# A change to a kernel

A Trainium2 kernel in Tile. Each change is traced through the code before it is run; then its result is given, and at the end why.

## The inputs

From the reference program:

~~~python
D_MODEL = 2048
BATCH = 1
SEQ = 256
DEPTH = 1
D_RNN = 2048
RNN_BLOCKS = 16
RNN_BLOCK_W = D_RNN // RNN_BLOCKS
CONV_W = 4
LRU_C = 8.0
HEAD_DIM = 128
HEADS_PER_GROUP = 8
DILATED_GROUPS = ((128, 1), (512, 4), (2048, 16))
N_GROUPS = len(DILATED_GROUPS)
N_ATTN_HEADS = N_GROUPS * HEADS_PER_GROUP
D_QKV = N_ATTN_HEADS * HEAD_DIM
D_ATTN_OUT = HEADS_PER_GROUP * HEAD_DIM
ATTN_BLOCK = 128
ROPE_THETA = 500000.0
ROT_DIM = HEAD_DIM // 4
NORM_EPS = 1e-6
SPLIT_SIZES = (D_RNN, D_RNN, D_QKV, D_QKV, D_QKV, D_ATTN_OUT, D_MODEL, D_MODEL)
D_IN_TOTAL = 2 * D_RNN + 3 * D_QKV + D_ATTN_OUT + 2 * D_MODEL
kernel_name = "hybrid_rglru_dilated_attn_block"
_drawn_inputs = setup_inputs
def setup_inputs(seed: int = 0) -> dict:
    key = jax.random.key(seed)
    ks = jax.random.split(key, 16)
    f32 = jnp.float32
    nrm = lambda k, shape, scale: jax.random.normal(k, shape, f32) * scale
    u = jax.random.uniform(ks[8], (DEPTH, D_RNN), f32, 0.9, 0.999)
    s = u ** (1.0 / LRU_C)
    lru_lambda = jnp.log(s) - jnp.log1p(-s)
    return {
        "x": jax.random.normal(ks[0], (BATCH, SEQ, D_MODEL), f32),
        "ln_pre_g": 1.0 + nrm(ks[1], (DEPTH, D_MODEL), 0.02),
        "w_in": nrm(ks[2], (DEPTH, D_MODEL, D_IN_TOTAL), D_MODEL ** -0.5),
        "conv_w": nrm(ks[3], (DEPTH, CONV_W, D_RNN), CONV_W ** -0.5),
        "conv_b": nrm(ks[4], (DEPTH, D_RNN), 0.02),
        "w_rg": nrm(ks[5], (DEPTH, RNN_BLOCKS, RNN_BLOCK_W, RNN_BLOCK_W), RNN_BLOCK_W ** -0.5),
        "b_rg": nrm(ks[6], (DEPTH, D_RNN), 0.02),
        "w_ig": nrm(ks[7], (DEPTH, RNN_BLOCKS, RNN_BLOCK_W, RNN_BLOCK_W), RNN_BLOCK_W ** -0.5),
        "b_ig": nrm(ks[9], (DEPTH, D_RNN), 0.02),
        "lru_lambda": lru_lambda,
        "w_rnn_out": nrm(ks[10], (DEPTH, D_RNN, D_MODEL), D_RNN ** -0.5),
        "w_attn_out": nrm(ks[11], (DEPTH, D_ATTN_OUT, D_MODEL), D_ATTN_OUT ** -0.5),
        "w_o": nrm(ks[12], (DEPTH, D_MODEL, D_MODEL), D_MODEL ** -0.5),
        "ln_post_g": 1.0 + nrm(ks[13], (DEPTH, D_MODEL), 0.02),
    }
def setup_inputs(seed=0):
    import zlib
    import numpy as np
    out = dict(_drawn_inputs(seed))
    spreads = {}
    factors = {'b_rg': 8.0, 'b_ig': 8.0, 'ln_post_g': 3.925}
    for name, (base, spread) in spreads.items():
        noise = np.random.default_rng([zlib.crc32(name.encode()), seed]).standard_normal(out[name].shape)
        drawn = base * np.exp(spread * noise) if base else spread * noise
        out[name] = __import__('jax').numpy.asarray(drawn.astype(out[name].dtype))
    for name, factor in factors.items():
        out[name] = (out[name] * factor).astype(out[name].dtype)
    return out
~~~

## The kernel

This version passes the check below. Lines that stand in the diff are not repeated here, as marked.

~~~python
import math
from contextlib import ExitStack
import concourse.bass as bass
import concourse.tile as tile
from concourse import mybir
from concourse._compat import with_exitstack
F32 = mybir.dt.float32
F32R = mybir.dt.float32r
AF = mybir.ActivationFunctionType
ALU = mybir.AluOpType
AX = mybir.AxisListType
P = 128
D = 2048
S = 256
NK = D // P
GRP = 512
HD = 128
NH = 8
NG = 3
ROT = 32
EPS = 1e-6
SCALE = HD ** -0.5
OFF_RX = 0
OFF_RG = 2048
OFF_Q = 4096
OFF_K = OFF_Q + 3072
OFF_V = OFF_K + 3072
OFF_AG = OFF_V + 3072
OFF_GR = OFF_AG + 1024
OFF_GA = OFF_GR + 2048
CW, CB, BR, BI, LAM, GP = 0, 4, 5, 6, 7, 8
NPAR = 9
# ... lines 33 to 39 stand in the diff
                                          mybir.EngineType.Pool}))
    const = ctx.enter_context(tc.tile_pool(name="const", bufs=1))
    big = ctx.enter_context(tc.tile_pool(name="big", bufs=1))
    raw = ctx.enter_context(tc.tile_pool(name="raw", bufs=3))
    spl = ctx.enter_context(tc.tile_pool(name="spl", bufs=4))
    work = ctx.enter_context(tc.tile_pool(name="work", bufs=2))
    ps_acc = ctx.enter_context(tc.tile_pool(name="ps_acc", bufs=2, space=bass.MemoryType.PSUM))
    ps_aux = ctx.enter_context(tc.tile_pool(name="ps_aux", bufs=4, space=bass.MemoryType.PSUM))
# ... lines 48 to 57 stand in the diff
        for t in range(2):
            nc.vector.transpose(tr[:, t].rearrange("p e n -> p (e n)"), srcs[t])
        d4 = dst.rearrange("p (t b n) -> p t b n", t=2, b=4)
        for b in range(4):
            yield 1.0
            for e in range(4):
                nc.sync.dma_start(d4[e * 32:(e + 1) * 32, :, b, :], tr[b * 32:(b + 1) * 32, :, e, :])
    def split_turned(t, name):
        h, l = bigt(f"{name}h", F32R), bigt(f"{name}l", F32R)
        src, h4, l4 = (a.rearrange(f"p ({o}) -> p u c i", u=8, c=4, i=32)
# ... lines 68 to 73 stand in the diff
    def tick():
        now[0] += 1
        heavy = True
        for job in list(jobs):
            if job[0] <= now[0] and (heavy or job[2]):
                heavy = heavy and job[2]
                step(job)
    def step(job):
        try:
            d = next(job[1])
            job[2] = isinstance(d, float)
            job[0] = now[0] + int(d)
        except StopIteration:
            jobs.remove(job)
    def spawn(gen):
        job = [now[0], gen, False]
        jobs.append(job)
        step(job)
    def finish_jobs():
        while jobs:
            tick()
    ones = const.tile([P, P], F32, name="ones")
    nc.gpsimd.memset(ones, 1.0)
    first = const.tile([P, 1], F32, name="first")
    nc.scalar.activation(first, ones[:, 0:1], AF.Copy)
    warm = ps_aux.tile([P, GRP], F32, name="warm", tag="aux")
    for _ in range(WARM):
# ... lines 101 to 107 stand in the diff
            nc.sync.dma_start(par_sb, par)
# ... lines 109 to 129 stand in the diff
            c0 = g * 1024 + half * GRP
            plan += [(w_in, OFF_Q + c0, NK, f"q{g}{half}"), (w_in, OFF_K + c0, NK, f"k{g}{half}")]
        plan += [(w_in, OFF_V + g * 1024 + half * GRP, NK, f"v{g}{half}") for g in range(NG)]
        plan.append((w_in, OFF_AG + half * GRP, NK, f"ag{half}"))
    plan += [(w_in, OFF_GA + j * GRP, NK, f"ga{j}") for j in range(4)]
    for j in range(4):
        plan += [(w_in, OFF_RX + j * GRP, NK, f"rx{j}"), (w_in, OFF_RG + j * GRP, NK, f"rg{j}")]
        if j < 2:
            plan += [(w_attn_out, jj * GRP, 8, f"ao{jj}") for jj in (2 * j, 2 * j + 1)]
        elif j == 2:
            plan.append((w_in, OFF_GR, NK, "gr0"))
    plan += [(w_in, OFF_GR + j * GRP, NK, f"gr{j}") for j in range(1, 4)]
    plan += [(w_rnn_out, j * GRP, NK, f"ro{j}") for j in range(4)]
    plan += [(w_o, j * GRP, range(3), f"o{j}") for j in range(2)] + [(w_o, j * GRP, [3], f"o{j}") for j in range(2)]
    plan += [(w_o, j * GRP, NK, f"o{j}") for j in range(2, 4)]
    def raw_stream():
        first = True
        for w, col0, nk, tag in plan:
            for kq in range(nk // 4) if isinstance(nk, int) else nk:
                t = raw.tile([P, 4, GRP], F32, name=f"raw_{tag}_{kq}", tag="raw")
                n = 4 if not first else 1 if kq == 0 else 2
                xs = load_x(kq, n) if first else iter(())
                for k0 in range(0, 4, n):
                    if n > 1:
                        next(xs, None)
                    r0 = (kq * 4 + k0) * P
                    nc.sync.dma_start(t[:, k0:k0 + n, :], w[r0:r0 + n * P, col0:col0 + GRP]
                                      .rearrange("(k p) n -> p k n", p=P))
                    if n == 1:
                        next(xs)
                yield tag, kq * 4, n, t, xs
            first = False
    def weight_stream():
        raws, queue = raw_stream(), []
        while True:
            while len(queue) < 3:
                r = next(raws, None)
                if r is None:
                    break
                queue.append(r)
            if not queue:
                return
            tag, kk0, n, t, xs = queue[0]
            for k in range(0, 4, 2):
                h = spl.tile([P, 2, GRP], F32R, name=f"wh_{tag}_{kk0 + k}", tag="wh")
                l = spl.tile([P, 2, GRP], F32R, name=f"wl_{tag}_{kk0 + k}", tag="wl")
                m = min(n, 2)
                for i in range(0, 2, m):
                    if m == 2:
                        next(xs, None)
                    src = t[:, k + i:k + i + m, :]
                    nc.scalar.activation(h[:, i:i + m, :], src, AF.Copy)
                    nc.vector.tensor_tensor(l[:, i:i + m, :], src, h[:, i:i + m, :].bitcast(F32), op=ALU.subtract)
                    if m == 1:
                        next(xs)
                if k == 2:
                    queue.pop(0)
                    for r in raws:
                        queue.append(r)
                        break
                yield tag, kk0 + k, [(h[:, kk, :], l[:, kk, :]) for kk in range(2)]
    stream = weight_stream()
    ready = []
    def next_pair(tag):
        while len(ready) <= AHEAD:
            p = next(stream, None)
            if p is None:
                break
            ready.append(p)
        p = ready.pop(0)
        assert p[0] == tag
        return p[1], p[2]
    def mm_tok(acc, t, k, lh, ll, wh, wl, nk):
        ts = slice(t * P, (t + 1) * P)
        acc = acc[t] if isinstance(acc, list) else acc[:, t, :]
# ... lines 205 to 211 stand in the diff
            k0, pair = next_pair(tag)
# ... lines 213 to 256 stand in the diff
        lam = par_sb[:, LAM, :]
        e, z, z2, acc = (sp[:, i, :] for i in range(4))
        yield 3
        nc.vector.tensor_scalar(z, lam, -1.0, None, op0=ALU.mult)
        nc.vector.tensor_tensor(z, z, lam, op=ALU.max)
        nc.scalar.activation(e, z, AF.Exp, scale=-1.0)
        yield 1
        nc.vector.tensor_scalar(z, e, 2.0, None, op0=ALU.add)
        nc.vector.reciprocal(z, z)
        nc.vector.tensor_tensor(z, z, e, op=ALU.mult)
        nc.vector.tensor_tensor(z2, z, z, op=ALU.mult)
        nc.vector.tensor_scalar(acc, z2, 1.0 / 19, 1.0 / 17, op0=ALU.mult, op1=ALU.add)
        for n in (15, 13, 11, 9, 7, 5, 3, 1):
            nc.vector.tensor_tensor(acc, acc, z2, op=ALU.mult)
            nc.vector.tensor_scalar(acc, acc, 1.0 / n, None, op0=ALU.add)
            if n % 4 == 3:
                yield 2
        nc.vector.tensor_tensor(acc, acc, z, op=ALU.mult)
# ... lines 275 to 284 stand in the diff
        for i, w in enumerate((w_rg, w_ig)):
            nc.sync.dma_start(gw[:, i * 512:(i + 1) * 512].rearrange("p (n d) -> p n d", d=P),
# ... lines 287 to 303 stand in the diff
        yield 1
        xch, xcl = split(xc, f"xc{j}")
        yield 2
        rt, it = bigt(f"rt{j}"), bigt(f"it{j}")
        for c in range(4):
            if c:
                yield 1
            n = j * 4 + c
            cs = slice(c * S, (c + 1) * S)
            pg = ps_aux.tile([P, 2, S], F32, name=f"pg{n}", tag="aux")
            for i in range(2):
                ws = slice((i * 4 + c) * P, (i * 4 + c + 1) * P)
                nc.tensor.matmul(pg[:, i, :], gwh[:, ws], xch[:, cs], start=(i == 0), stop=False, skip_group_check=True)
                nc.tensor.matmul(pg[:, i, :], gwh[:, ws], xcl[:, cs], start=False, stop=False, skip_group_check=True)
# ... lines 318 to 324 stand in the diff
            if c == 2:
                yield 2
            n = j * 4 + c
# ... lines 328 to 334 stand in the diff
        nc.scalar.activation(th, th, AF.Sqrt, scale=-1.0)
        yield 2
        nc.vector.tensor_tensor(it, it, th, op=ALU.mult)
        yield 1
        h = bigt(f"h{j}")
        hsv[j] = h
        for c in range(4):
            cs = slice(c * S, (c + 1) * S)
# ... lines 343 to 363 stand in the diff
    qkv = {}
    def qk_group(kind, g, half, acc):
        tr = bigt(f"{kind}T{g}{half}")
        hf = ROT // 2
        rs = []
        for t in range(2):
            if t:
                yield 1
            r = work.tile([P, 4, 4, 32], F32, name=f"{kind}r{g}{half}{t}", tag="rope")
            nc.scalar.activation(r.rearrange("p e h j -> p h e j"), acc[:, t, :].rearrange("p (h e j) -> p h e j", h=4, e=4),
                                 AF.Copy, scale=rstd[:, t:t + 1])
            m = work.tile([P, 2, 4, ROT], F32, name=f"{kind}m{g}{half}{t}", tag="ropem")
            rot = r[:, 0]
            cosb = trig_sb[:, t, 0, :].unsqueeze(1).to_broadcast([P, 4, ROT])
            nc.vector.tensor_tensor(m[:, 0], rot, cosb, op=ALU.mult)
            for o in range(2):
                sn = trig_sb[:, t, 1, o * hf:(o + 1) * hf].unsqueeze(1).to_broadcast([P, 4, hf])
                nc.vector.tensor_tensor(m[:, 1, :, o * hf:(o + 1) * hf], rot[:, :, (1 - o) * hf:(2 - o) * hf], sn,
                                        op=ALU.mult)
            nc.vector.tensor_tensor(rot, m[:, 0], m[:, 1], op=ALU.add)
            rs.append(r.rearrange("p e h j -> p (e h j)"))
        yield from turn(tr, rs, f"{kind}{g}{half}")
        yield 5
        if g == 0:
# ... lines 388 to 394 stand in the diff
    def v_group(g, half, acc):
        v = bigt(f"v{g}{half}")
        v4 = v.rearrange("p (t h d) -> p t h d", t=2, d=HD)
        for t in range(2):
            nc.scalar.activation(v4[:, t].rearrange("p h d -> p (h d)"), acc[:, t, :], AF.Copy,
                                 scale=rstd[:, t:t + 1])
        qkv["v", g, half] = v4
    sgate = {}
    def attn_gate(half, acc):
        z = bigt(f"agz{half}")
        sg = bigt(f"ags{half}")
        z3, s3 = (a.rearrange("p (t n) -> p t n", n=GRP) for a in (z, sg))
        for t in range(2):
            nc.scalar.activation(z3[:, t], acc[:, t, :], AF.Copy, scale=rstd[:, t:t + 1])
            nc.scalar.activation(s3[:, t], acc[:, t, :], AF.Sigmoid, scale=rstd[:, t:t + 1])
        nc.vector.tensor_tensor(z, z, sg, op=ALU.mult)
        sgate[half] = z3
    prob, rden = {}, {}
    def scores(half, hh):
        h = half * 4 + hh
        while ("k", 2, half) not in qkv or ("q", 2, half) not in qkv:
            yield 1
        rden[h] = const.tile([P, 2, 4], F32, name=f"rd{h}")
        (qh, ql), (kh, kl) = qkv["q", 0, half], qkv["k", 0, half]
        exs = []
        for t in range(2):
            if t:
                yield 1
            ts = slice(t * P, (t + 1) * P)
            st = rden[h][:, t]
            ss = ps_aux.tile([P, GRP], F32, name=f"ss{h}{t}", tag="aux")
            nc.tensor.matmul(ss[:, :S], qh[:, hh, ts], kh[:, hh, :], start=True, stop=False)
            nc.tensor.matmul(ss[:, :S], qh[:, hh, ts], kl[:, hh, :], start=False, stop=False)
            nc.tensor.matmul(ss[:, :S], ql[:, hh, ts], kh[:, hh, :], start=False, stop=True)
            for g in (1, 2):
                nc.tensor.matmul(ss[:, (g + 1) * P:(g + 2) * P], qkv["q", g, half][:, hh, ts],
                                 qkv["k", g, half][:, t, :, hh, :], start=True, stop=True)
            sm = work.tile([P, GRP], F32, name=f"sm{h}{t}", tag="sm")
            nc.vector.tensor_tensor_reduce(out=sm, in0=ss, in1=mask_sb[:, t], scale=1.0, scalar=-3e38, op0=ALU.add,
                                           op1=ALU.max, accum_out=st[:, 0:1])
            nc.vector.tensor_scalar(st[:, 1:2], st[:, 0:1], -SCALE, None, op0=ALU.mult)
            ex = work.tile([P, GRP], F32, name=f"ex{h}{t}", tag="ex")
            nc.scalar.activation(ex.rearrange("p (e c j) -> p c e j", e=4, c=4),
                                 sm.rearrange("p (c e j) -> p c e j", c=4, e=4),
                                 AF.Exp, bias=st[:, 1:2], scale=SCALE, accum_out=st[:, 2:3])
            exs.append(ex)
        yield 1
        nc.vector.reciprocal(rden[h][:, :, 3:4], rden[h][:, :, 2:3])
        pt = bigt(f"pt{h}")
        yield from turn(pt, exs, f"p{h}")
# ... lines 445 to 452 stand in the diff
        h = half * 4 + hh
        if hh == 0:
            og[half] = [work.tile([P, 4, 4, 32], F32, name=f"og{half}{t}", tag="og") for t in range(2)]
        oo = ps_aux.tile([P, GRP], F32, name=f"oo{h}", tag="aux")
        for t in range(2):
            ts = slice(t * P, (t + 1) * P)
            for c, (g, kt) in enumerate(((0, 0), (0, 1), (1, t), (2, t))):
                nc.tensor.matmul(oo[:, ts], prob[h][:, t, c, :], qkv["v", g, half][:, kt, hh, :],
                                 start=(c == 0 and t == 0), stop=(c == 3), skip_group_check=True)
        for t in range(2):
            ts = slice(t * P, (t + 1) * P)
            nc.vector.scalar_tensor_tensor(og[half][t][:, :, hh, :], oo[:, ts].rearrange("p (e j) -> p e j", e=4),
                                           rden[h][:, t, 3:4],
                                           sgate[half][:, t, hh * HD:(hh + 1) * HD].rearrange("p (e j) -> p e j", e=4),
                                           op0=ALU.mult, op1=ALU.mult)
        if hh == 3:
            yield 1
# ... lines 470 to 476 stand in the diff
        yield n
        yield from gen
    for half in range(2):
        for g in range(NG):
            if half == 0 and g == 0:
                spawn(norm_stats("q", proj_tok(xh, xl, NK, "q00")))
                nc.sync.dma_start(trig_sb, trig)
                nc.sync.dma_start(mask_sb, masks)
                spawn(qk_group("k", g, half, proj_tok(xh, xl, NK, "k00")))
            else:
                spawn(qk_group("q", g, half, proj_tok(xh, xl, NK, f"q{g}{half}")))
# ... lines 488 to 507 stand in the diff
        for t in range(2):
            nc.vector.tensor_tensor(ya[j][:, t], acc[:, t, :], ya[j][:, t], op=ALU.mult)
# ... lines 510 to 517 stand in the diff
        elif j == 2:
            gr.append(gate(0, "gr"))
    for j in range(1, 4):
        gr.append(gate(j, "gr"))
    finish_jobs()
    mh, ml = {}, {}
    def merge(j, acc):
        m3, mt, ms = gr[j], bigt(f"mt{j}"), []
        for t in range(2):
            if t:
                yield 1
            nc.vector.tensor_tensor(m3[:, t], acc[:, t, :], m3[:, t], op=ALU.mult)
            m = work.tile([P, GRP], F32, name=f"m{j}{t}", tag="ex")
            nc.vector.tensor_tensor(m.rearrange("p (e c j) -> p c e j", e=4, c=4), *(
                a[:, t].rearrange("p (c e j) -> p c e j", c=4, e=4) for a in (m3, ya[j])), op=ALU.add)
            ms.append(m)
        yield from turn(mt, ms, f"m{j}")
        yield 3
        h, l = split_turned(mt, f"m{j}")
        for c in range(4):
            mh[j * 4 + c], ml[j * 4 + c] = (a[:, c * S:(c + 1) * S] for a in (h, l))
    gp = [bigt(f"gp{i}") for i in range(2)]
    xres = [[bigt(f"xres{t}{i}") for i in range(2)] for t in range(2)]
    def load_last():
        for i in range(2):
            nc.sync.dma_start(gp[i], g_post[i * 1024:(i + 1) * 1024].partition_broadcast(P))
# ... lines 544 to 550 stand in the diff
    spawn(after(2, load_last()))
    y = [[bigt(f"y{t}{i}") for i in range(2)] for t in range(2)]
    fin = const.tile([P, 2, 8], F32, name="fin")
    def square(j, t, acc):
        s2 = work.tile([P, GRP], F32, name=f"sq{j}{t}", tag="sm")
        nc.scalar.activation(s2, acc, AF.Square, accum_out=fin[:, t, j:j + 1])
    def gain(j, t, acc):
        cs = slice((j % 2) * GRP, (j % 2 + 1) * GRP)
        nc.vector.tensor_tensor(y[t][j // 2][:, cs], acc, gp[j // 2][:, cs], op=ALU.mult)
    def last(t, acc):
        f = fin[:, t]
        square(3, t, acc)
        nc.scalar.activation(f[:, 5:6], f[:, 3:4], AF.Sqrt, bias=f[:, 4:5], scale=1.0 / D)
        nc.vector.reciprocal(f[:, 6:7], f[:, 5:6])
        hw = GRP // 2
        for j, c0, c1 in ((1, 0, hw), (1, hw, GRP), (0, 0, GRP), (2, 0, GRP), (3, 0, GRP)):
            if j == 3:
                gain(3, t, acc)
            cs = slice((j % 2) * GRP + c0, (j % 2) * GRP + c1)
            yj, xj = y[t][j // 2][:, cs], xres[t][j // 2][:, cs]
            if j == 0:
                nc.scalar.activation(yj, yj, AF.Copy, scale=f[:, 6:7])
                nc.gpsimd.tensor_tensor(yj, yj, xj, op=ALU.add)
            else:
                nc.vector.scalar_tensor_tensor(yj, yj, f[:, 6:7], xj, op0=ALU.mult, op1=ALU.add)
        for j, c0, c1 in ((1, 0, hw), (1, hw, GRP), (2, 0, GRP), (0, 0, GRP), (3, 0, GRP)):
            cs = slice((j % 2) * GRP + c0, (j % 2) * GRP + c1)
            nc.sync.dma_start(out[t * P:(t + 1) * P, j * GRP + c0:j * GRP + c1], y[t][j // 2][:, cs])
    accs = [proj_tok(mh, ml, NK, f"o{j}", steps=6) for j in range(2)]
    for j in range(3):
        acc = proj_tok(mh, ml, NK, f"o{j}", *((accs[j], 2) if j < 2 else ()))
        for t in range(2):
            square(j, t, acc[:, t, :])
            gain(j, t, acc[:, t, :])
    finish_jobs()
    for t in range(2):
        nc.vector.tensor_reduce(fin[:, t, 4:5], fin[:, t, 0:3], axis=AX.X, op=ALU.add)
        nc.vector.tensor_scalar(fin[:, t, 4:5], fin[:, t, 4:5], 1.0 / D, EPS, op0=ALU.mult, op1=ALU.add)
    acc = [ps_aux.tile([P, GRP], F32, name=f"acc_o3{t}", tag="aux") for t in range(2)]
    held = []
    for i in range(NK // 2):
        k0, pair = next_pair("o3")
        if i < NK // 4:
            for kk, (wh, wl) in enumerate(pair):
                for t in range(2):
                    mm_tok(acc, t, k0 + kk, mh, ml, wh, wl, NK)
        else:
            held.append((k0, pair))
    for t in range(2):
        for k0, pair in held:
# ... lines 601 to 611 stand in the diff
        own = tok[t * P:(t + 1) * P][None, :]
        d0 = q - tok[None, :]
        d1 = q - own
        masks[t, :, :S][(d0 >= 0) & (d0 <= 128)] = 0.0
        masks[t, :, S:S + P][(d1 >= 0) & (d1 % 4 == 0) & (d1 <= 512)] = 0.0
        masks[t, :, S + P:][(d1 >= 0) & (d1 % 16 == 0) & (d1 <= 2048)] = 0.0
    half = ROT // 2
    inv = np.exp(np.float32(-math.log(500000.0)) * np.arange(half, dtype=np.float32) * np.float32(2.0 / ROT))
    ang = tok.astype(np.float32)[:, None] * inv[None, :].astype(np.float32)
    cos, sin = np.cos(ang), np.sin(ang)
    trig = np.stack([np.concatenate([cos, cos], 1), np.concatenate([-sin, sin], 1)], 1).astype(np.float32)
    trig = trig.reshape(2, P, 2, ROT).transpose(1, 0, 2, 3)
    return np.ascontiguousarray(masks.transpose(1, 0, 2)), np.ascontiguousarray(trig)
def kernel(x, ln_pre_g, w_in, conv_w, conv_b, w_rg, b_rg, w_ig, b_ig, lru_lambda,
           w_rnn_out, w_attn_out, w_o, ln_post_g):
    import numpy as np
# ... lines 628 to 640 stand in the diff
    nc = bacc.Bacc("TRN2", target_bir_lowering=False, num_devices=1)
    arrays, args = {}, []
    for name in _INS:
        a = np.ascontiguousarray(given[name])
        arrays[f"in_{name}_dram"] = a
        args.append(nc.dram_tensor(f"in_{name}_dram", a.shape, mybir.dt.from_np(a.dtype), kind="ExternalInput").ap())
    args.append(nc.dram_tensor("out_0_dram", (S, D), F32, kind="ExternalOutput").ap())
    with tile.TileContext(nc, schedule_with_timeline_sim=True) as tc:
# ... lines 649 to 652 stand in the diff
~~~

## The check

Each version is built for the chip and then run in the instruction-level simulator with its race detector on. The run must end, and the outputs must be finite and agree with the reference within bounds. A version can fail by a data race, a semaphore race, a deadlock, NaN or inf, wrong values, a read of memory that it has not written, or a refusal by the build. The simulator fills memory that was never written with NaN and refuses most reads of bytes that still belong to an earlier tile. Tile gives a tile its slot at its first write; tiles of one tag take their slots in the order in which the code first writes them, while other ready work may be reordered; a deadlock over slots is found when the kernel is built.

## Change 1, to the kernel above

~~~diff
--- before.py
+++ after.py
@@ -33,7 +33,7 @@
 WARM = 11
 AHEAD = 3
 @with_exitstack
-def hybrid_block(ctx: ExitStack, tc: tile.TileContext, x, xt, par, g_post, w_in, w_rg, w_ig,
+def hybrid_block(ctx: ExitStack, tc: tile.TileContext, xc_rows, xct, xn_rows, xnt, par, g_post, w_in, w_rg, w_ig,
                  w_rnn_out, w_attn_out, w_o, masks, trig, out):
     nc = tc.nc
     ctx.enter_context(tc.manual_schedule(engines={mybir.EngineType.SP, mybir.EngineType.PE, mybir.EngineType.Activation, mybir.EngineType.DVE,
@@ -48,10 +48,10 @@
     NBIG = 28
     def bigt(name, dt=F32):
         return big.tile([P, 1024], dt, name=name, tag="big", bufs=NBIG)
-    def split(src, name, eng=None):
+    def split(src, name):
         h, l = bigt(f"{name}h", F32R), bigt(f"{name}l", F32R)
         nc.scalar.activation(h, src, AF.Copy)
-        (eng or nc.vector).tensor_tensor(l, src, h.bitcast(F32), op=ALU.subtract)
+        nc.vector.tensor_tensor(l, src, h.bitcast(F32), op=ALU.subtract)
         return h, l
     def turn(dst, srcs, name):
         tr = work.tile([P, 2, 4, P], F32, name=f"tr{name}", tag="turn")
@@ -68,6 +68,14 @@
                        for a, o in ((t, "u c i"), (h, "c u i"), (l, "c u i")))
         nc.scalar.activation(h4, src, AF.Copy)
         nc.vector.tensor_tensor(l4, src, h4.bitcast(F32), op=ALU.subtract)
+        return h, l
+    def split_in_time(t, name):
+        h, l = bigt(f"{name}h", F32R), bigt(f"{name}l", F32R)
+        s5 = t.rearrange("p (r w c i) -> p w c r i", r=4, w=2, c=4, i=32)
+        h5, l5 = (a.rearrange("p (c w i r) -> p w c r i", r=4, w=2, c=4, i=32) for a in (h, l))
+        for w in range(2):
+            nc.scalar.activation(h5[:, w], s5[:, w], AF.Copy)
+            nc.vector.tensor_tensor(l5[:, w], s5[:, w], h5[:, w].bitcast(F32), op=ALU.subtract)
         return h, l
     jobs = []
     now = [0]
@@ -101,7 +109,11 @@
         nc.tensor.matmul(warm[:, 0:P], ones, ones, start=True, stop=True)
     par_sb = const.tile([P, NPAR, NK], F32, name="par_sb")
     xh, xl = [], []
-    sq = [bigt("sq0"), bigt("sq1")]
+    def split_x(t, h, l, q, k):
+        s = slice(k * S, (k + 1) * S)
+        gk = par_sb[:, GP, q * 4 + k:q * 4 + k + 1]
+        nc.scalar.activation(h[:, s], t[:, s], AF.Copy, scale=gk)
+        nc.vector.scalar_tensor_tensor(l[:, s], t[:, s], gk, h[:, s].bitcast(F32), op0=ALU.mult, op1=ALU.subtract)
     def load_x(q, n):
         t, h, l = bigt(f"xr{q}"), bigt(f"xh{q}", F32R), bigt(f"xl{q}", F32R)
         if q == 0:
@@ -109,21 +121,36 @@
         for k0 in range(0, 4, n):
             r0 = q * 512 + k0 * P
             nc.sync.dma_start(t[:, k0 * S:(k0 + n) * S].rearrange("p (k n) -> p k n", n=S),
-                              xt[r0:r0 + n * P, :].rearrange("(k p) n -> p k n", p=P))
+                              xct[r0:r0 + n * P, :].rearrange("(k p) n -> p k n", p=P))
             yield
         for k in range(4):
             s = slice(k * S, (k + 1) * S)
-            gk = par_sb[:, GP, q * 4 + k:q * 4 + k + 1]
-            nc.scalar.activation(h[:, s], t[:, s], AF.Copy, scale=gk)
-            nc.vector.scalar_tensor_tensor(l[:, s], t[:, s], gk, h[:, s].bitcast(F32), op0=ALU.mult, op1=ALU.subtract)
+            split_x(t, h, l, q, k)
             xh.append(h[:, s])
             xl.append(l[:, s])
-            if k == 3:
-                nc.gpsimd.tensor_tensor(sq[min(q, 1)], t, t, op=ALU.mult)
-                if q:
-                    nc.gpsimd.tensor_tensor(sq[0], sq[0], sq[1], op=ALU.add)
             if (k + 1) % n == 0 or n == 4:
                 yield
+    nh, nl = [], []
+    def load_in_time():
+        ts = [bigt(f"xnr{q}") for q in range(2)]
+        def fetch(q):
+            nc.sync.dma_start(ts[q].rearrange("p (k n) -> p k n", n=S),
+                              xnt[q * 512:(q + 1) * 512, :].rearrange("(k p) n -> p k n", p=P))
+        fetch(0)
+        yield
+        fetch(1)
+        yield
+        for q in range(4):
+            h, l = bigt(f"nh{q}", F32R), bigt(f"nl{q}", F32R)
+            if q >= 2:
+                ts.append(bigt(f"xnr{q}"))
+                fetch(q)
+            for k in range(4):
+                split_x(ts[q], h, l, q, k)
+                nh.append(h[:, k * S:(k + 1) * S])
+                nl.append(l[:, k * S:(k + 1) * S])
+                if k % 2:
+                    yield
     plan = []
     for half in range(2):
         for g in range(NG):
@@ -205,7 +232,7 @@
         nc.tensor.matmul(acc, lh[k][:, ts], wh, start=(k == 0), stop=False)
         nc.tensor.matmul(acc, lh[k][:, ts], wl, start=False, stop=False)
         nc.tensor.matmul(acc, ll[k][:, ts], wh, start=False, stop=(k == nk - 1))
-    def proj_tok(lh, ll, nk, tag, acc=None, steps=None):
+    def proj_tok(lh, ll, nk, tag, acc=None, steps=None, along=iter(())):
         if acc is None:
             acc = ps_acc.tile([P, 2, GRP], F32, name=f"acc_{tag}", tag="acc")
         for _ in range(steps or nk // 2):
@@ -213,44 +240,29 @@
             for kk, (wh, wl) in enumerate(pair):
                 for t in range(2):
                     mm_tok(acc, t, k0 + kk, lh, ll, wh, wl, nk)
-            tick()
-        return acc
-    def proj_chan(tag):
-        acc = ps_acc.tile([P, 4, S], F32, name=f"acc_{tag}", tag="acc")
-        for _ in range(NK // 2):
-            k0, pair = next_pair(tag)
-            for kk, (wh, wl) in enumerate(pair):
-                k = k0 + kk
-                for c in range(4):
-                    cs = slice(c * P, (c + 1) * P)
-                    nc.tensor.matmul(acc[:, c, :], wh[:, cs], xh[k], start=(k == 0 and c % 2 == 0),
-                                     stop=False, skip_group_check=True)
-                    nc.tensor.matmul(acc[:, c, :], wh[:, cs], xl[k], start=False, stop=False,
-                                     skip_group_check=True)
-                    nc.tensor.matmul(acc[:, c, :], wl[:, cs], xh[k], start=False, stop=(k == NK - 1),
-                                     skip_group_check=True)
+            next(along, None)
             tick()
         return acc
     mask_sb = const.tile([P, 2, GRP], F32, name="mask_sb")
     trig_sb = const.tile([P, 2, 2, ROT], F32, name="trig_sb")
     rstd = const.tile([P, 2], F32, name="rstd")
-    rstd_bc = const.tile([P, S], F32, name="rstd_bc")
+    rstd_t = const.tile([P, 2], F32, name="rstd_t")
+    def row_stats(dst, rows, name):
+        ss = const.tile([P, 2, 2], F32, name=f"ss{name}")
+        xs = [bigt(f"xs{name}{i}") for i in range(2)]
+        for t in range(2):
+            for i in range(2):
+                nc.sync.dma_start(xs[i], rows[t * P:(t + 1) * P, i * 1024:(i + 1) * 1024])
+            yield 2
+            for i in range(2):
+                nc.scalar.activation(xs[i], xs[i], AF.Square, accum_out=ss[:, t, i:i + 1])
+                yield 1
+        nc.vector.tensor_reduce(dst, ss, axis=AX.X, op=ALU.add)
+        nc.vector.tensor_scalar(dst, dst, 1.0 / D, EPS, op0=ALU.mult, op1=ALU.add)
+        nc.scalar.activation(dst, dst, AF.Sqrt)
+        nc.vector.reciprocal(dst, dst)
     def norm_stats(kind, acc):
-        s = sq[0]
-        nc.gpsimd.tensor_tensor(s[:, 0:512], s[:, 0:512], s[:, 512:1024], op=ALU.add)
-        nc.gpsimd.tensor_tensor(s[:, 0:256], s[:, 0:256], s[:, 256:512], op=ALU.add)
-        yield 5
-        pb = ps_aux.tile([P, 512], F32, name="pb", tag="aux")
-        nc.tensor.matmul(pb[:, 0:S], ones, s[:, 0:S], start=True, stop=True)
-        for t in range(2):
-            nc.tensor.matmul(pb[:, S + t:S + t + 1], s[:, t * P:(t + 1) * P], ones[:, 0:1], start=False, stop=True,
-                             skip_group_check=True)
-        for dst, src in ((rstd_bc, pb[:, 0:S]), (rstd, pb[:, S:S + 2])):
-            nc.vector.tensor_scalar(dst, src, 1.0 / D, EPS, op0=ALU.mult, op1=ALU.add)
-        for dst in (rstd_bc, rstd):
-            nc.scalar.activation(dst, dst, AF.Sqrt)
-            nc.vector.reciprocal(dst, dst)
-        yield 1
+        yield from row_stats(rstd, xc_rows, "c")
         yield from qk_group(kind, 0, 0, acc)
     sp = const.tile([P, 4, NK], F32, name="sp")
     def softplus():
@@ -275,10 +287,6 @@
         nc.vector.tensor_scalar(e, lam, -1.0, 0.0, op0=ALU.mult, op1=ALU.max)
         nc.vector.scalar_tensor_tensor(e, acc, 2.0, e, op0=ALU.mult, op1=ALU.add)
         nc.vector.tensor_scalar(e, e, -8.0, None, op0=ALU.mult)
-    def natural(ap):
-        return ap.rearrange("p (l q r) -> p r q l", l=16, q=4, r=4)
-    def classes(ap):
-        return ap.rearrange("p (r q l) -> p r q l", l=16, q=4, r=4)
     hsv = {}
     def load_gates(j):
         gw = bigt(f"gw{j}")
@@ -287,17 +295,26 @@
                               w[j * 4:j * 4 + 4].rearrange("n c d -> c n d"))
         return gw
     def rnn_front(j, acc, gw, nsp):
-        u, xc = bigt(f"u{j}"), bigt(f"xc{j}")
-        for c in range(4):
-            cs = slice(c * S, (c + 1) * S)
-            nc.vector.tensor_tensor(natural(u[:, cs]), classes(acc[:, c, :]), classes(rstd_bc), op=ALU.mult)
-        gwh, gwl = split(gw, f"gw{j}", nc.gpsimd)
+        us = []
+        for t in range(2):
+            if t:
+                yield 1
+            r = work.tile([P, 4, 4, 32], F32, name=f"ur{j}{t}", tag="rope")
+            nc.scalar.activation(r.rearrange("p e n j -> p n e j"), acc[:, t, :].rearrange("p (n e j) -> p n e j", n=4, e=4),
+                                 AF.Copy, scale=rstd_t[:, t:t + 1])
+            us.append(r.rearrange("p e n j -> p (e n j)"))
+        ut, u, xc = bigt(f"ut{j}"), bigt(f"u{j}"), bigt(f"xc{j}")
+        yield from turn(ut, us, f"u{j}")
+        yield 1
+        gwh, gwl = split(gw, f"gw{j}")
+        yield 3
+        nc.scalar.activation(u.rearrange("p (n v i) -> p v n i", n=4, v=8), ut.rearrange("p (v n i) -> p v n i", v=8, n=4), AF.Copy)
         for c in range(4):
             yield 1
             n, c0 = j * 4 + c, c * S
             def pp(i):
                 return par_sb[:, i, n:n + 1]
-            nc.gpsimd.tensor_scalar(xc[:, c0:c0 + S], u[:, c0:c0 + S], pp(CW + 3), pp(CB), op0=ALU.mult, op1=ALU.add)
+            nc.scalar.activation(xc[:, c0:c0 + S], u[:, c0:c0 + S], AF.Identity, scale=pp(CW + 3), bias=pp(CB))
             for back in (1, 2, 3):
                 nc.vector.scalar_tensor_tensor(xc[:, c0 + back:c0 + S], u[:, c0:c0 + S - back], pp(CW + 3 - back),
                                                xc[:, c0 + back:c0 + S], op0=ALU.mult, op1=ALU.add)
@@ -318,7 +335,7 @@
                 nc.tensor.matmul(pg[:, i, :], gwl[:, ws], xch[:, cs], start=False, stop=True, skip_group_check=True)
             nc.scalar.activation(rt[:, cs], pg[:, 0, :], AF.Sigmoid, bias=par_sb[:, BR, n:n + 1])
             nc.scalar.activation(it[:, cs], pg[:, 1, :], AF.Sigmoid, bias=par_sb[:, BI, n:n + 1])
-        nc.gpsimd.tensor_tensor(it, it, xc, op=ALU.mult)
+        nc.vector.tensor_tensor(it, it, xc, op=ALU.mult)
         yield 1
         a, th = bigt(f"a{j}"), bigt(f"th{j}")
         for c in range(4):
@@ -328,7 +345,7 @@
             cs = slice(c * S, (c + 1) * S)
             nc.scalar.activation(a[:, cs], rt[:, cs], AF.Exp, scale=nsp[:, n:n + 1])
             nc.scalar.activation(th[:, cs], rt[:, cs], AF.Tanh, scale=nsp[:, n:n + 1])
-        nc.gpsimd.tensor_tensor(rt, a, a, op=ALU.mult)
+        nc.scalar.activation(rt, a, AF.Square)
         yield 2
         nc.vector.scalar_tensor_tensor(th, rt, 1.0, th, op0=ALU.add, op1=ALU.mult)
         yield 1
@@ -343,21 +360,29 @@
             nc.vector.tensor_tensor_scan(h[:, cs], a[:, cs], it[:, cs], 0.0, ALU.mult, ALU.add)
     rnn_h, rnn_l = {}, {}
     def rnn_back(j, acc):
-        z = bigt(f"z{j}")
-        z4 = z.rearrange("p (c n) -> p c n", n=S)
-        nc.vector.tensor_tensor(z4, acc, rstd_bc.unsqueeze(1).to_broadcast([P, 4, S]), op=ALU.mult)
-        sg = bigt(f"sg{j}")
-        nc.scalar.activation(sg, z, AF.Sigmoid)
-        nc.gpsimd.tensor_tensor(z, z, sg, op=ALU.mult)
-        yield 2
+        zs = []
+        for t in range(2):
+            if t:
+                yield 1
+            z = work.tile([P, 4, 4, 32], F32, name=f"zr{j}{t}", tag="rope")
+            sg = work.tile([P, 4, 4, 32], F32, name=f"sg{j}{t}", tag="ex")
+            src = acc[:, t, :].rearrange("p (n e j) -> p n e j", n=4, e=4)
+            for o, f in ((z, AF.Copy), (sg, AF.Sigmoid)):
+                nc.scalar.activation(o.rearrange("p e n j -> p n e j"), src, f, scale=rstd_t[:, t:t + 1])
+            z, sg = (o.rearrange("p e n j -> p (e n j)") for o in (z, sg))
+            nc.vector.tensor_tensor(z, z, sg, op=ALU.mult)
+            zs.append(z)
+        zt = bigt(f"zt{j}")
+        yield from turn(zt, zs, f"z{j}")
+        yield 3
         while j not in hsv:
             yield 1
         yield 1
-        for c in range(4):
-            cs = slice(c * S, (c + 1) * S)
-            nc.vector.tensor_tensor(classes(z[:, cs]), classes(z[:, cs]), natural(hsv[j][:, cs]), op=ALU.mult)
-        yield 1
-        h, l = split(z, f"rn{j}", nc.gpsimd)
+        z = bigt(f"z{j}")
+        z4, h4 = (o.rearrange("p (n v i) -> p n v i", n=4, v=8) for o in (z, hsv[j]))
+        nc.vector.tensor_tensor(z4, zt.rearrange("p (v n i) -> p n v i", v=8, n=4), h4, op=ALU.mult)
+        yield 1
+        h, l = split(z, f"rn{j}")
         for c in range(4):
             rnn_h[j * 4 + c] = h[:, c * S:(c + 1) * S]
             rnn_l[j * 4 + c] = l[:, c * S:(c + 1) * S]
@@ -388,7 +413,7 @@
             qkv[kind, g, half] = tuple(a.rearrange("p (c n) -> p c n", c=4) for a in split_turned(tr, f"{kind}s{half}"))
         elif kind == "q":
             q = bigt(f"qc{g}{half}")
-            nc.gpsimd.tensor_copy(q.rearrange("p (h u i) -> p u h i", h=4, u=8), tr.rearrange("p (u h i) -> p u h i", u=8, h=4))
+            nc.scalar.activation(q.rearrange("p (h u i) -> p u h i", h=4, u=8), tr.rearrange("p (u h i) -> p u h i", u=8, h=4), AF.Copy)
             qkv[kind, g, half] = q.rearrange("p (h n) -> p h n", h=4)
         else:
             qkv[kind, g, half] = tr.rearrange("p (t b h i) -> p t b h i", t=2, b=4, h=4)
@@ -445,8 +470,8 @@
         yield 3
         prob[h] = bigt(f"pr{h}").rearrange("p (t c n) -> p t c n", t=2, c=4)
         for t in range(2):
-            nc.gpsimd.tensor_copy(prob[h][:, t].rearrange("p c (b i) -> p b c i", b=4),
-                                  pt[:, t * GRP:(t + 1) * GRP].rearrange("p (b c i) -> p b c i", b=4, c=4))
+            nc.scalar.activation(prob[h][:, t].rearrange("p c (b i) -> p b c i", b=4),
+                                 pt[:, t * GRP:(t + 1) * GRP].rearrange("p (b c i) -> p b c i", b=4, c=4), AF.Copy)
     aoh, aol = {}, {}
     og = {}
     def weighted(half, hh):
@@ -470,7 +495,7 @@
             ot = bigt(f"ot{half}")
             yield from turn(ot, [o.rearrange("p e h j -> p (e h j)") for o in og[half]], f"o{half}")
             yield 3
-            h, l = split_turned(ot, f"at{half}")
+            h, l = split_in_time(ot, f"at{half}")
             for c in range(4):
                 aoh[half * 4 + c], aol[half * 4 + c] = (a[:, c * S:(c + 1) * S] for a in (h, l))
     def after(n, gen):
@@ -488,20 +513,23 @@
                 spawn(qk_group("k", g, half, proj_tok(xh, xl, NK, f"k{g}{half}")))
         for hh in range(4):
             spawn(after(3, scores(half, hh)))
+        if half:
+            spawn(row_stats(rstd_t, xn_rows, "t"))
         for g in range(NG):
             v_group(g, half, proj_tok(xh, xl, NK, f"v{g}{half}"))
-        attn_gate(half, proj_tok(xh, xl, NK, f"ag{half}"))
+        x2 = load_in_time() if half else iter(())
+        attn_gate(half, proj_tok(xh, xl, NK, f"ag{half}", along=x2))
         for hh in range(4):
             spawn(after(2, weighted(half, hh)))
-    def gate(j, nm):
-        acc = proj_tok(xh, xl, NK, f"{nm}{j}")
+    def gate(j, nm, along=iter(())):
+        acc = proj_tok(nh, nl, NK, f"{nm}{j}", along=along)
         s = bigt(f"{nm}{j}").rearrange("p (t n) -> p t n", n=GRP)
         for t in range(2):
-            nc.scalar.activation(s[:, t], acc[:, t, :], AF.Sigmoid, scale=rstd[:, t:t + 1])
+            nc.scalar.activation(s[:, t], acc[:, t, :], AF.Sigmoid, scale=rstd_t[:, t:t + 1])
         return s
     nsp = sp[:, 0, :]
     spawn(after(2, softplus()))
-    ya = [gate(j, "ga") for j in range(4)]
+    ya = [gate(j, "ga", x2) for j in range(4)]
     finish_jobs()
     def y_attn(j):
         acc = proj_tok(aoh, aol, 8, f"ao{j}")
@@ -510,8 +538,8 @@
     gr = []
     for j in range(4):
         gw = load_gates(j)
-        spawn(rnn_front(j, proj_chan(f"rx{j}"), gw, nsp))
-        spawn(rnn_back(j, proj_chan(f"rg{j}")))
+        spawn(rnn_front(j, proj_tok(nh, nl, NK, f"rx{j}"), gw, nsp))
+        spawn(rnn_back(j, proj_tok(nh, nl, NK, f"rg{j}")))
         if j < 2:
             y_attn(2 * j)
             y_attn(2 * j + 1)
@@ -544,7 +572,7 @@
             yield 5
         for t in range(2):
             for i in range(2):
-                nc.sync.dma_start(xres[t][i], x[t * P:(t + 1) * P, i * 1024:(i + 1) * 1024])
+                nc.sync.dma_start(xres[t][i], xn_rows[t * P:(t + 1) * P, i * 1024:(i + 1) * 1024])
                 yield 4
     for j in range(4):
         spawn(merge(j, proj_tok(rnn_h, rnn_l, NK, f"ro{j}")))
@@ -601,11 +629,11 @@
             for kk, (wh, wl) in enumerate(pair):
                 mm_tok(acc, t, k0 + kk, mh, ml, wh, wl, NK)
         last(t, acc[t])
-_INS = ["x", "xt", "par", "g_post", "w_in", "w_rg", "w_ig", "w_rnn_out", "w_attn_out", "w_o", "masks", "trig"]
+_INS = ["xc_rows", "xct", "xn_rows", "xnt", "par", "g_post", "w_in", "w_rg", "w_ig", "w_rnn_out", "w_attn_out", "w_o", "masks", "trig"]
 def _constants():
     import numpy as np
     n = np.arange(S)
-    tok = (n // 64) + 4 * ((n % 64) // 16) + 16 * (n % 16)
+    tok = (n // 64) + 4 * (n % 64)
     masks = np.full((2, P, GRP), -1e30, np.float32)
     for t in range(2):
         q = tok[t * P:(t + 1) * P][:, None]
@@ -628,13 +656,14 @@
     import concourse.bacc as bacc
     from concourse.bass_utils import run_bass_kernel_spmd as run
     x = np.asarray(x)
-    xp = np.ascontiguousarray(x[0].reshape(16, 4, 4, D).transpose(2, 1, 0, 3).reshape(S, D))
+    xn = x[0]
+    xp = np.ascontiguousarray(xn.reshape(64, 4, D).transpose(1, 0, 2).reshape(S, D))
     rows = [np.asarray(conv_w)[0], np.asarray(conv_b), np.asarray(b_rg), np.asarray(b_ig),
             np.asarray(lru_lambda), np.asarray(ln_pre_g)]
     par = np.concatenate(rows, 0).reshape(NPAR, NK, P).transpose(2, 0, 1)
     masks, trig = _constants()
     given = {
-        "x": xp, "xt": xp.T, "par": par, "g_post": np.asarray(ln_post_g)[0], "w_in": np.asarray(w_in)[0],
+        "xc_rows": xp, "xct": xp.T, "xn_rows": xn, "xnt": xn.T, "par": par, "g_post": np.asarray(ln_post_g)[0], "w_in": np.asarray(w_in)[0],
         "w_rg": np.asarray(w_rg)[0], "w_ig": np.asarray(w_ig)[0], "w_rnn_out": np.asarray(w_rnn_out)[0],
         "w_attn_out": np.asarray(w_attn_out)[0], "w_o": np.asarray(w_o)[0], "masks": masks, "trig": trig,
     }
@@ -649,4 +678,4 @@
         hybrid_block(tc, *args)
     r = run(nc, [arrays], core_ids=[0])
     got = r.results[0]["out_0_dram"]
-    return np.ascontiguousarray(got.reshape(4, 4, 16, D).transpose(2, 1, 0, 3)).reshape(1, S, D)
+    return got.reshape(1, S, D)
~~~

### Trace

1. Hunks in order.
- Signature: `x, xt` become `xc_rows, xct, xn_rows, xnt`.
- `split` loses `eng`.
- `split_in_time` is new: two `big` tiles, class order to time order.
- `sq` goes; `split_x` is factored out; `load_in_time` is new (`xnr*`, `nh*`, `nl*` in tag `big`).
- `proj_tok` gains `along`; `proj_chan` goes.
- `rstd_bc` goes; `rstd_t` and `row_stats` are new (`xs*` in `big`, `ss*` in `const`). `norm_stats` now runs `row_stats` first.
- `rnn_front` and `rnn_back` work on token rows and `turn` (tags `rope`, `ex`, `turn`).
- Several Pool operations move to ScalarE or VectorE.
- `weighted` uses `split_in_time`; gates use `nh`, `nl`, `rstd_t`.
- `_constants`, the host permutation and the output order change.

2. Host order. `xn.reshape(64, 4, D).transpose(1, 0, 2)` puts token 4m+r in row 64r+m. The formula `(n // 64) + 4 * (n % 64)` gives row 65 token 5, and the host gives r=1, m=1, token 5. Rows 0..127 hold residues 0 and 1 mod 4, so keys at distance 4 or 16 stay in their own tile, as the `own` masks need. The orders agree.

3. `split_in_time`. `turn` leaves columns as (u, c, i) with row 32u+i. With u = 2r+w the row is 64r+32w+i, whose token is r+4(32w+i) = 128w+4i+r. The target `(c w i r)` places it at 256c+128w+4i+r. Each operand has three free dims, like `split_turned`. The values are right.

4. RNN layout. `ut` is (v n i), and the ScalarE copy makes `u` (n v i), that is 256n+token. The convolution and scan then run in natural time. `AF.Identity` with `scale=pp(CW + 3), bias=pp(CB)` is func(scale*in+bias), the same affine as before. `z4`, `zt` and `h4` index alike. `xn_rows` and the final reshape are in time order too.

5. Is `rstd` written before its first reader? This needs the job clock. `spawn` steps a job at once, and `step` sets `job[0] = now[0] + int(d)`. `proj_tok` ticks NK // 2 = 8 times.
- q00 ends at now = 8 and `norm_stats` is spawned. It emits two DMAs into `xs`, then `yield 2`: due 10.
- k00 ticks 9..16. At 10: Square t=0,i=0, due 11. At 11: Square i=1, due 12. At 12: the t=1 DMAs, `yield 2`, due 14. At 14: Square, due 15. At 15: Square, due 16.
- At 16: `tensor_reduce`, `Sqrt`, `reciprocal` on `rstd`.
No other job is in the list yet, so nothing delays these. `rstd` is emitted at tick 16, the last tick of k00, and the k job is spawned just after it. The reader comes after the writer by a hair.

6. What else happens at tick 16? `yield from row_stats(...)` returns and `yield from qk_group(kind, 0, 0, acc)` goes on in the same step. For t=0 it emits the write of `qr000` with tag `rope`, its rotation, and then stops at `if t: yield 1`, due 17. Then `spawn(qk_group("k", g, half, ...))` steps at once at now = 16 and writes `kr000`, tag `rope`, stopping at its own `yield 1`, due 17.

7. Next, q10's projection starts. Its step 0 is emitted, then tick 17. The jobs list holds the q job first, and it is due. It emits `qr001`, tag `rope`. The k job is due too, but `heavy` is now False and its `job[2]` is False, so it is left to tick 18 at least.

8. Are there slots for this order? `rope` comes from `work`, `bufs=2`. First writes in emission order are `qr000` (slot A), `kr000` (slot B), `qr001`. The third needs A or B back.
- Last reader of `qr000`: `nc.vector.transpose(tr[:, t]..., srcs[t])` in `turn`, reached only after the t=1 trip of the same generator.
- Last reader of `kr000`: the k job's `turn`, emitted later still.
So both slots are held when `qr001` is to be written.

9. Could the transpose of `qr000` be run ahead of `qr001`'s write to free A? The transpose itself reads only `qr000`. But `tc.manual_schedule(engines={... DVE, ...})` names VectorE, and the order written there is: `m[:, 0]` from `rot` of `qr001`, the two sine products, the add, then the two transposes. The products on `qr001` must wait for the ScalarE write of `qr001`, which waits for A, which waits for a transpose behind those products on the same VectorE queue. The Trainium skill states that the VectorE queue is strict FIFO, so a queue already filled in that order cannot step around it either. This closes a cycle: ScalarE write `qr001` → release of `qr000` → VectorE transpose → VectorE product on `qr001` → ScalarE write. The `kr000` slot gives no exit: its transpose is later still, behind `kr001`, which also needs a slot.

10. Was this order absent before? The old `norm_stats` had `yield 5` then `yield 1` from now = 8, so q's t=0 came at 14 and its t=1 plus `turn` start at 15, before the k job was spawned at 16. Only `qr000, qr001` shared the tag then. The new eight ticks of `row_stats` move the first trip to 16, which is exactly what makes it interleave.

11. The PSUM side at the same place. q10's accumulator takes the `acc` slot of q00 (`ps_acc`, `bufs=2`), whose t=1 read is the stalled activation of `qr001`. PE waits as well. That wait alone would be no cycle, since this read does not need q10's products; it only joins the blocked set.

12. Remaining places. `row_stats` reuses `xs` for t=1 after the Squares, a WAR that Tile tracks. `reduce` of `[P, 2, 2]` to `[P, 2]` over X is well formed. For `rstd_t`, the row job is spawned before three v projections and the gate, 32 ticks, and `finish_jobs()` precedes the RNN part; other heavy jobs compete, so its order against the first `gate` rests on a longer count, not worked out here. `load_in_time` yields 2 + 8 times against 8 ticks of ag1, and `gate` continues `x2`. With `along` advanced after the matmuls, ga0 step 0 needs `nh[0]` and `nh[1]`, emitted by the third advance, so they exist. In ga0 the last two advances give `nh[12..15]`, before steps 6 and 7. Sound.

13. Weighing. The layouts and the arithmetic hold. The fault met first is the `rope` slot cycle at tick 17, fixed by emission order and not by timing, so it is certain while the build allocates slots. The forecast is that the build reports a deadlock before any value is computed.

Verdict before the run: it deadlocks (chance of passing: 4 in 100).

### Result

The version deadlocked.

~~~text
DeadlockException: Deadlock detected!
Tile acc_q10_492 (needed by I-499, InstMatmult from kernel.py::232) is waiting for a slot of tag 'acc' of pool 'ps_acc' (bufs=2); all of that tag's slots are held by acc_k00_329, acc_q00_100.
Tile qr001_511 (needed by I-512, InstActivation from kernel.py::398) is waiting for a slot of tag 'rope' of pool 'work' (bufs=2); all of that tag's slots are held by kr000_485, qr000_477.
If the tiles on a line above must be live at the same time, raise bufs= for their tag or give some of them another tag.
  line 677, in kernel: with tile.TileContext(nc, schedule_with_timeline_sim=True) as tc:
~~~

## Trying a fix

Steps 6 to 9 found it: `qr001` (I-512) lacks a `rope` slot, held by `kr000_485` and `qr000_477`; `acc_q10_492` (I-499) waits behind, as step 11 says. The patch writes and transposes each pair in one job step, in `rnn_front` and `rnn_back` too.

~~~diff
--- before.py
+++ after.py
@@ -298,6 +298,4 @@
         us = []
         for t in range(2):
-            if t:
-                yield 1
             r = work.tile([P, 4, 4, 32], F32, name=f"ur{j}{t}", tag="rope")
             nc.scalar.activation(r.rearrange("p e n j -> p n e j"), acc[:, t, :].rearrange("p (n e j) -> p n e j", n=4, e=4),
@@ -363,6 +361,4 @@
         zs = []
         for t in range(2):
-            if t:
-                yield 1
             z = work.tile([P, 4, 4, 32], F32, name=f"zr{j}{t}", tag="rope")
             sg = work.tile([P, 4, 4, 32], F32, name=f"sg{j}{t}", tag="ex")
@@ -393,6 +389,4 @@
         rs = []
         for t in range(2):
-            if t:
-                yield 1
             r = work.tile([P, 4, 4, 32], F32, name=f"{kind}r{g}{half}{t}", tag="rope")
             nc.scalar.activation(r.rearrange("p e h j -> p h e j"), acc[:, t, :].rearrange("p (h e j) -> p h e j", h=4, e=4),
~~~

Both `rope` writes and their transposes now fall in one step, so no other job can take a slot between. Both accumulator reads are emitted at spawn, so in `rnn_back` they precede the second `ao` projection, whose weight splits could otherwise wait on them. `turn` tiles start one tick earlier, with at most two live by the count. The tightest total is `big`, about 28 of 28 near `gr1`; left-out lines and that total are the remaining risk. Chance of passing: 80 in 100.

The patched version passed the check.

The run confirms that the check passes with all three `yield 1` lines gone; it was not run on a chip. The hunks in `rnn_front` and `rnn_back` were not tested alone, so neither their need nor the forecast's `big` total is proven. The patch cures the fault and gives up the one-tick spacing between each pair of accumulator reads. `scores` and `merge` still keep an `ex` tile across a yield, and rest on job order.

## Why change 1 failed

The deciding rule comes from code and message: the work that frees a slot must not itself wait, through a tile or through the written order of its engine, for work that needs the tile waiting for that slot. That VectorE does not step around its queue is from the Trainium skill, which gives it as strict FIFO.

Before the change nothing in `turn` gave this protection. Only the clock did: the q job had emitted its second trip and its transposes one tick before the k job was spawned.

On a chip. The build stops while the instructions are being ordered, so no program exists and nothing reaches a chip.

The trace in hindsight. Steps 5 to 9 decided it, and they hold. Step 10 is right that the old yields, 5 and 1 from tick 8, gave 14 and 15. Step 11 matches the `acc` line: a consequence, with no cycle of its own. Step 12 left the order of `rstd_t` against the first `gate` open. The patched version leaves `row_stats` and its spawn as they were and gives right values, so that order holds there. The other counts of step 12 recompute: 32 ticks, ten yields, and `nh[12..15]` filled by the first two advances of ga0.

To carry over. When a change lengthens the yields ahead of a cooperative job, recount the tick at which each job first writes a shared tag. Check that the last reader of a held tile does not stand, on its engine, behind work that waits for the next tile of that tag, where that tile finds all of the tag's slots held. One sufficient form is that every job that uses the tag holds no more tiles of it than there are slots and has no yield between its first write of the tag and the last reads of those tiles. Where a tile is held across a yield, a second job may take the remaining slot, so the safety rests on the order of the jobs or on enough slots.
